# A change to a kernel

A Trainium2 kernel in raw Bass. Each change is traced through the code before it is run; then its result is given, and at the end why.

## The inputs

From the reference program:

~~~python
D_MODEL = 1024
BATCH = 1
SEQ = 128
DEPTH = 1
DEC_BATCH = 1
DEC_SEQ = 128
PAST_LEN = 128
GRID_W = 64
EPS = 1e-6
SSM_WIDTH = D_MODEL // 2
SSM_GROUP = 16
SSM_GROUPS = SSM_WIDTH // SSM_GROUP
SSM_STATE = 64
MLA_HEADS = 8
QK_NOPE = 64
QK_ROPE = 32
V_DIM = 64
Q_RANK = 384
KV_RANK = 256
MLA_WIDTH = MLA_HEADS * V_DIM
MIX_WIDTH = SSM_WIDTH + MLA_WIDTH
IN_WIDTH = SSM_WIDTH + Q_RANK + KV_RANK + QK_ROPE
IN_SPLITS = (SSM_WIDTH, SSM_WIDTH + Q_RANK, SSM_WIDTH + Q_RANK + KV_RANK)
ROPE_BASE = 10000.0
Q_BLOCK = 128
N_KEYS = 128
N_EXPERTS = N_KEYS * N_KEYS
PEER_HEADS = 8
PEER_TOPK = 16
KEY_DIM = 128
TOKEN_BLOCK = 128
kernel_name = "hymba_s5_mla_peer_prefix_dit"
F32 = jnp.float32
~~~

The reference program's inputs, by name, type and shape:

~~~text
x_prompt: float32 [1, 128, 1024]
x_sample: float32 [1, 128, 1024]
c: float32 [1, 1024]
cache_ckv: float32 [1, 1, 128, 256]
cache_krope: float32 [1, 1, 128, 32]
state_ssm: float32 [1, 1, 2, 2, 32, 64]
c_ctx: float32 [1024]
w_mod: float32 [1, 1024, 6144]
b_mod: float32 [1, 6144]
norm1: float32 [1, 1024]
w_in: float32 [1, 1024, 1184]
ssm_lam_re: float32 [1, 2, 32, 64]
ssm_lam_im: float32 [1, 2, 32, 64]
ssm_log_dt: float32 [1, 2, 32]
ssm_b_re: float32 [1, 2, 32, 64, 16]
ssm_b_im: float32 [1, 2, 32, 64, 16]
ssm_c_re: float32 [1, 2, 32, 16, 64]
ssm_c_im: float32 [1, 2, 32, 16, 64]
ssm_d: float32 [1, 512]
w_glu: float32 [1, 512, 512]
q_norm: float32 [1, 384]
w_uq: float32 [1, 384, 768]
kv_norm: float32 [1, 256]
w_uk: float32 [1, 256, 512]
w_uv: float32 [1, 256, 512]
w_out: float32 [1, 1024, 1024]
norm2: float32 [1, 1024]
w_query: float32 [1, 1024, 2048]
sub_keys: float32 [1, 8, 2, 128, 128]
u_table: float32 [1, 16384, 1024]
v_table: float32 [1, 16384, 1024]
final_norm: float32 [1024]
~~~

## The kernel

This version passes the check below. Parts that the changes do not touch are left out, as marked.

~~~python
import math
from contextlib import ExitStack
import numpy as np
import concourse.bass as bass
from concourse import mybir
F32 = mybir.dt.float32
U32 = mybir.dt.uint32
ALU = mybir.AluOpType
ACT = mybir.ActivationFunctionType
AX = mybir.AxisListType
P = 128
G = 2
D = 1024
KD = D // P
EPS = 1e-6
SSM = 512
# ... lines 17 to 19 left out
NC = SSM // P
# ... lines 21 to 25 left out
QKV = QR + ROPE + KVR
# ... lines 27 to 29 left out
PH, TOPK, NKEYS = 8, 16, 128
HI = PH * 2
PICKS = PH * TOPK
BATCH = 4
NB = PICKS // BATCH
NU = G * NB
DEEP = 12
SLOTS = 16
UNITS = 8
# ... lines 39 to 44 left out
LOW = -3.0e38
# ... lines 46 to 50 left out
PAGES += [(f"mod1.{k}", 1 + k % 3) for k in range(1, 8)] + [("glu", 3), ("out0.1", 1)]
PAGES += [("mod2a.0", 15), ("out1.1", 14), ("out0.0", 2), ("mod2a.1", 8), ("out1.0", 13), ("mod2a.2", 9), ("mod2a.3", 15), ("query0.0", 8), ("query0.1", 9)]
PAGES += [(f"mod2b.{i}", (15, 3)[i % 2]) for i in range(4)]
PAGES += [("query1.0", LATE2), ("query1.1", LATE), ("query2.0", 1), ("query2.1", 14), ("query3.0", 8), ("query3.1", 9)]
# ... lines 55 to 66 stand in the diff
        if pick in arriving:
            queue.insert(0, (arriving[pick], None))
        page_, prior = queue.pop(0)
        rows.append(page_)
# ... lines 71 to 73 left out
        if pick - 2 in ADDED:
            queue.append((rows[pick - 2], pick - 2))
        if pick not in ADDED and (page_ != 15 or pick >= 45):
            queue.append((page_, pick))
    return rows, before, uses
ADDED = [2, 5, 9, 13] + list(range(41, 96, 4))
# ... lines 80 to 103 left out
    for name, bank in order:
# ... lines 105 to 110 left out
def layer(nc, x_prompt, x_sample, consts_in, powers_in, w_mod01, w_mod2, b_mod, w_in_u, w_in_qkv, bmat, cmat,
# ... lines 112 to 115 left out
    ROW, ROW_BEFORE, ROW_USE = row_plan()
    with ExitStack() as ctx:
        def sb(name, shape, dt=F32):
            return ctx.enter_context(nc.sbuf_tensor(name, shape, dt))
        def sem(name):
            return ctx.enter_context(nc.semaphore(name))
# ... lines 122 to 128 left out
        mem = sb("mem", [P, MEM])
# ... lines 130 to 134 left out
        hT = sb("hT", [P, KD, G * P])
        mixT = hT
        modrow = sb("modrow", [P, 3, 512])
        brow = sb("brow", [P, 512])
        scol = sb("scol", [P, KD, 32])
        krope = sb("krope", [P, 3, ROPE])
        cqT1 = sb("cqT1", [P, QR])
        ones0 = sb("ones0", [P, 2 * SL])
# ... lines 143 to 149 stand in the diff
            cut[name] = consts[:, at:at + n]
            at += n
        ccol = cut["ccol"].rearrange("p (k g) -> p k g", k=KD)
        lam_sb, dcol, n1col, n2col, qncol, kvcol = (cut[k] for k in ("lam", "dcol", "n1col", "n2col", "qncol", "kvcol"))
# ... lines 154 to 159 left out
        def part(n):
            o[0] += n
            return small[:, o[0] - n:o[0]]
        msx, rstd = part(2), part(2)
        ms_a, rstd_a = part(4), part(4)
        ms_2, rstd_2 = part(2), part(2)
        ms_f, rstd_f = part(2), part(2)
        rad4 = part(DT)
        hlast = part(2 * DT)
        pair_sel = part(4)
        acol, bcol = part(G * KD).rearrange("p (g k) -> p g k", g=G), part(G * KD).rearrange("p (g k) -> p g k", g=G)
        mx, nb, rs, rr = part(8), part(8), part(8), part(8)
        dots, gel, wts = part(SLOTS), part(SLOTS), part(SLOTS)
        krt = part(2 * ROPE).rearrange("p (i a d) -> p i a d", i=2, a=1)
        ssum, rsum = part(2), part(2)
# ... lines 175 to 180 stand in the diff
            o[0] += n
            return mem[:, o[0] - n:o[0]]
        tops = part(64).rearrange("p (i n) -> p i n", i=4)
        topi = part(64).bitcast(U32).rearrange("p (i n) -> p i n", i=4)
        topf = part(64).rearrange("p (i n) -> p i n", i=4)
        best = part(UP).rearrange("p (a n) -> p a n", a=2)
        pos = part(UP).bitcast(U32).rearrange("p (a n) -> p a n", a=2)
# ... lines 188 to 255 left out
        side = modrow[:, 0:3:2, :]
        g2b = late[:, 2048:4096].rearrange("p (g n) -> p g n", g=G)
        fnb, out2 = late[:, 4096:5120], late[:, 5120:6144]
# ... lines 259 to 267 left out
        def row_of(pick):
            return page(ROW[pick])
        filled = [sem(f"bank{b}_filled") for b in range(8)]
        emptied = [sem(f"bank{b}_emptied") for b in range(8)]
        landed = {p: sem(f"page{p}_landed") for p in (0, 1, 2, 3, 4, 5, 6, 7, 8, 9, 13, 14, 15, LATE, LATE2)}
        uq_tail_in = sem("uq_tail_in")
        mod_used = sem("mod_used")
        consts_here, powers_in_, x_in, b_in, c_in, brow_in, late_in = (
            sem(n) for n in ("consts_here", "powers_here", "x_in", "b_in", "c_in", "brow_in", "late_in"))
        kvb_in, keys_in, fn_in, cache_in = (sem(n) for n in ("kvb_in", "keys_in", "fn_in", "cache_in"))
        act_step, dve_step, pool_step, pool_set = sem("act_step"), sem("dve_step"), sem("pool_step"), sem("pool_set")
        silu_ready, dt_ready, lrp_ready, mag_ready, arg_ready, sine_ready, coef_used = (
            sem(n) for n in ("silu_ready", "dt_ready", "lrp_ready", "mag_ready", "arg_ready", "sine_ready", "coef_used"))
        angle_ready, tab_ready, xpow_ready, x0_ready, lag0_ready, ypow_ready = (
            sem(n) for n in ("angle_ready", "tab_ready", "xpow_ready", "x0_ready", "lag0_ready", "ypow_ready"))
        sqx_ready, rstdx_ready, xn_ready = sem("sqx_ready"), sem("rstdx_ready"), sem("xn_ready")
        cols_ready, forward_done, ones_ready, h0_ready = sem("cols_ready"), sem("forward_done"), sem("ones_ready"), sem("h0_ready")
        x0_zeroed = sem("x0_zeroed")
        sqa_ready, rstda_ready, latent_ready, ckv_ready, krope_ready = (
            sem(n) for n in ("sqa_ready", "rstda_ready", "latent_ready", "ckv_ready", "krope_ready"))
        dec_ready, bu_ready, bu_used, prod_ready, v_ready, g_ready, qd_ready, qp_ready, last_ready = (
            sem(n) for n in ("dec_ready", "bu_ready", "bu_used", "prod_ready", "v_ready", "g_ready",
                             "qd_ready", "qp_ready", "last_ready"))
        sum_ready, out_used, cols2_ready, rootd_ready = (sem(n) for n in ("sum_ready", "out_used", "cols2_ready", "rootd_ready"))
        qkv_used, first_ready = sem("qkv_used"), sem("first_ready")
        ut_in, toep_in = ([sem(f"{n}_in{c}") for c in range(NC)] for n in ("ut", "toep"))
        y_ready, ysb_ready, ysh_ready, y_read, yg_ready, ygh_ready, ssm_ready = (
            sem(n) for n in ("y_ready", "ysb_ready", "ysh_ready", "y_read", "yg_ready", "ygh_ready", "ssm_ready"))
        q_ready, k_ready, nb_ready, exp_ready, rr_ready, probs_ready = (
            sem(n) for n in ("q_ready", "k_ready", "nb_ready", "exp_ready", "rr_ready", "probs_ready"))
        g1_ready, sq2_ready, rstd2_ready, h2_ready, g2_ready = (
            sem(n) for n in ("g1_ready", "sq2_ready", "rstd2_ready", "h2_ready", "g2_ready"))
        scores_ready, best_ready, gexp_ready, idx_ready, gates_ready = (
            sem(n) for n in ("scores_ready", "best_ready", "gexp_ready", "idx_ready", "gates_ready"))
        row_landed = {p: sem(f"row{p}_landed") for p in sorted(set(ROW))}
        dots_ready, gel_ready, wts_ready, diag_ready, row_free, row_added = (
# ... lines 304 to 309 stand in the diff
        def wait_filled(eng, name):
            b, n = plan[name]
            eng.wait_ge(filled[b], n)
        def wait_emptied(eng, name):
            b, n = plan[name]
            eng.wait_ge(emptied[b], n)
        def empties(ins, name):
            ins.then_inc(emptied[plan[name][0]], 1)
        def page_at(name):
            return PAGES[ORDER[name]][1]
        def weight(name, cols, k):
            return page(page_at(name))[:, 0:k * cols].rearrange("p (k n) -> p k n", k=k)
# ... lines 322 to 341 left out
        def _(sp):
            def wait_used(name):
                if name in MOD:
                    sp.wait_ge(mod_used, MOD.index(name) + 1)
                else:
                    wait_filled(sp, LAST_USE[name])
            def load(name):
                n, at_ = ORDER[name], page_at(name)
                prior = [p for p, where in PAGES[:n] if where == at_]
                if prior:
                    wait_used(prior[-1])
                src = SRC[name]
                sp.dma_start(page(at_)[:, 0:src.shape[1]], src).then_inc(landed[at_], 16)
            def inputs_to_chunks(c):
                wait_emptied(sp, f"u_{c}")
                for j in range(4):
                    sp.dma_start(ut[:, c, j, :], us[32 * j:32 * j + 32, :, c, :]).then_inc(ut_in[c], 16)
            def kernel_windows(c):
                wait_emptied(sp, "K")
                for j in range(4):
                    rows = kern[32 * j:32 * j + 32, c, :]
                    windows = bass.AP(rows.tensor, rows.offset, [list(rows.ap[0]), [SP_, STEP], [1, STEP * SP_]])
                    sp.dma_start(toep[:, c, j, :], windows).then_inc(toep_in[c], 16)
            sp.dma_start(consts[:, :], consts_in).then_inc(consts_here, 16)
            sp.dma_start(powers.rearrange("p a k -> p (a k)"), powers_in).then_inc(powers_in_, 16)
            sp.dma_start(bm.rearrange("p r a q -> p (r a q)"), bmat).then_inc(b_in, 16)
            for k in range(2):
                load(f"mod0.{k}")
            sp.dma_start(x[:, 0, :], x_prompt).then_inc(x_in, 16)
            sp.dma_start(x[:, 1, :], x_sample).then_inc(x_in, 16)
            for k in range(2, 6):
                load(f"mod0.{k}")
            sp.wait_ge(pool_set, 1)
            sp.dma_start(brow[0:12, :], b_mod).then_inc(brow_in, 16)
            load("mod0.6")
            load("mod0.7")
            sp.dma_start(cm.rearrange("p r a q -> p (r a q)"), cmat).then_inc(c_in, 16)
            load("in_u.0")
            load("in_u.1")
            sp.dma_start(krope[:, 1, :], cache_krope).then_inc(late_in, 16)
            wait_filled(sp, "xT_0_1")
            sp.dma_start(kvb, kv_norm.to_broadcast([P, KVR])).then_inc(kvb_in, 16)
# ... lines 384 to 388 left out
            load("mod1.2")
            sp.wait_ge(coef_used, 1)
            load("uq")
            sp.dma_start(page(0)[:, 1344:1728], w_uq[:, 1920:2304]).then_inc(uq_tail_in, 16)
            load("ukv")
            load("mod1.3")
            for c in range(NC):
# ... lines 396 to 409 stand in the diff
            sp.dma_start(att[1].ckvn[:, 0, :], cache_ckv).then_inc(cache_in, 16)
            load("mod2b.0")
            load("mod2b.1")
            load("query1.0")
            load("mod2b.2")
            sp.wait_ge(sq2_ready, 1)
            load("query1.1")
            load("mod2b.3")
            for n in range(ORDER["query2.0"], len(PAGES)):
# ... lines 419 to 427 stand in the diff
        @block.tensor
        def _(pe):
            def start(name):
                b, n = plan[name]
                if n > 1:
                    pe.wait_ge(emptied[b], n - 1)
                return psum[:, b, :]
            def finish(ins, name):
                ins.then_inc(filled[plan[name][0]], 1)
            def arrived(name):
                at_ = page_at(name)
                pe.wait_ge(landed[at_], 16 * sum(where == at_ for _, where in PAGES[:ORDER[name] + 1]))
# ... lines 440 to 444 left out
            def quad_step(q, k):
                name = f"mq{q}"
                out = start(name) if k == 0 else bank(name)
                arrived(f"mod{q}.{k}")
                w = weight(f"mod{q}.{k}", 512, 4)
                for j in range(4):
                    mm = pe.matmul(out[32 * j:32 * j + 32, :], scol[:, k, :], w[:, j, :], start=k == 0, stop=k == KD - 1,
                                   tile_position=(0, 32 * j))
                if k < KD - 1:
                    mm.then_inc(mod_used, 1)
                else:
                    finish(mm, name)
                    wait_filled(pe, name)
                    pe.sem_inc(mod_used, 1)
                if k == (KD - 3, 0)[q]:
                    bias(q, range(4))
# ... lines 461 to 520 left out
            def kernels():
                pe.wait_ge(x0_ready, 8)
                pe.wait_ge(lag0_ready, 2)
                pe.wait_ge(ypow_ready, 2)
                out = start("K")
                for c in range(NC):
                    for d, at_, lo, hi in ((0, 3, 0, 4), (1, 0, 2, 6)):
                        for r in range(2):
                            for j in range(4):
                                a, o_ = 8 * c + 4 * d + j, 112 * c + SP_ * at_
                                mm = pe.matmul(out[32 * j:32 * j + 32, o_:o_ + SP_ * (hi - lo)], x0[:, a, r, :],
                                               ypow[:, r, a, lo:hi, :].rearrange("p k q -> p (k q)"),
                                               start=c == 0 and d == 0 and r == 0, stop=c == NC - 1 and d == 1 and r == 1,
                                               tile_position=(0, 32 * j), skip_group_check=True)
                finish(mm, "K")
# ... lines 536 to 561 left out
            def y_carried(u, d):
                if d:
                    pe.wait_ge(forward_done, u + 1)
                else:
                    pe.wait_ge(sum_ready, 2 * u + 2)
                out = psum[:, 4 + u % 2, :]
                for j in range(4):
                    a = 4 * d + j
                    for r in range(2):
                        for e in range(2):
                            es, hs = side_of(e), side_of(e ^ d)
                            mm = pe.matmul(out[es, 64 * j:64 * j + 64], ypow[hs, r, 8 * u + a, 1:5, :].rearrange("p k q -> p (k q)"),
                                           chunks(view(u, r)[hs, a, :, 0:CHUNKS], d),
                                           start=False, stop=j == 3 and d == 1 and r == 1, tile_position=(hs.start, es.start))
                mm.then_inc(y_ready if d else forward_done, 1)
# ... lines 577 to 584 left out
            def latents(g, ks):
                if ks[0] == 0:
                    start(f"cq_{g}")
                    start(f"kv_{g}")
                out, out2_ = bank(f"cq_{g}"), bank(f"kv_{g}")
                for k in ks:
                    arrived(f"qkv.{k // 3}")
                    w = page(page_at(f"qkv.{k // 3}"))[:, QKV * (k % 3):QKV * (k % 3) + QKV]
                    mm = pe.matmul(out[:, 0:QR + ROPE], hT[:, k, P * g:P * g + P], w[:, 0:QR + ROPE], start=k == 0, stop=k == KD - 1)
                    if k == KD - 1:
                        finish(mm, f"cq_{g}")
                    mm = pe.matmul(out2_[:, 0:KVR], hT[:, k, P * g:P * g + P], w[:, QR + ROPE:QKV], start=k == 0, stop=k == KD - 1)
                    if k == KD - 1:
                        finish(mm, f"kv_{g}")
                    elif g and k % 3 == 2:
                        mm.then_inc(qkv_used, 1)
            def latents_turned(g):
                pe.wait_ge(latent_ready, g + 1)
                if g:
                    pe.wait_ge(cache_in, 16)
                a = att[g]
                transposes(f"cqT_{g}", [a.cqn[:, P * k:P * k + P] for k in range(3)])
                transposes(f"ckvT_{g}", [a.ckvn[:, b, P * k:P * k + P] for b in range(a.blocks) for k in range(2)])
            def attention_queries(g, q):
                wait_emptied(pe, f"cqT_{g}")
                arrived("uq")
                out = start(f"q_{g}_{q}")
                for k in range(3):
                    if q == 1 and k == 2:
                        pe.wait_ge(uq_tail_in, 16)
                        w = page(0)[:, 1344:1728]
                    else:
                        w = page(page_at("uq"))[:, 384 * (3 * q + k):384 * (3 * q + k) + 384]
                    mm = pe.matmul(out[:, 0:384], att[g].cqT[:, k, :], w, start=k == 0, stop=k == 2)
                finish(mm, f"q_{g}_{q}")
            def attention_keys(g, b, kinds):
                wait_emptied(pe, f"ckvT_{g}")
                arrived("ukv")
                w = weight("ukv", 512, 4)
                for m, kind in enumerate("kv"):
                    if kind in kinds:
                        out = start(f"{kind}{att[g].b0 + b}")
                        for k in range(2):
                            mm = pe.matmul(out, att[g].ckvT[:, b, k, :], w[:, 2 * m + k, :], start=k == 0, stop=k == 1)
                        finish(mm, f"{kind}{att[g].b0 + b}")
# ... lines 630 to 639 left out
            def attention_scores(g, q):
                a = att[g]
                first = a.per * q // 4
                wait_emptied(pe, f"qT_{g}_{first}")
                for b in range(a.blocks):
                    wait_emptied(pe, f"kT_{a.b0 + b}_{first}")
# ... lines 646 to 711 left out
            def queries(g, n, i):
                if i == 0:
                    for q in range(2):
                        wait_emptied(pe, f"h2T_{g}_{q}")
                    start(f"qry_{g}_{n}")
                mm = query_part(f"qry_{g}_{n}", g, n, i)
                if i == 3:
                    finish(mm, f"qry_{g}_{n}")
            def first_queries():
                name = "qry_0_0a"
                out = start(name)
                for q in range(2):
                    wait_emptied(pe, f"h2T_0_{q}")
                    arrived(f"query0.{q}")
                    w = weight(f"query0.{q}", 512, 4)
                    for i in range(2):
                        for k in range(4):
# ... lines 729 to 734 stand in the diff
                finish(query_part("qry_0_0b", 0, 0, 3), "qry_0_0b")
            def score_parts(name, n, parts):
                pe.wait_ge(keys_in, 16)
                out = start(name)
                for i in parts:
                    mm = pe.matmul(out[:, P * i:P * i + P], qryT[:, i, :], keys_sb[:, 4 * n + i, :], start=True, stop=True)
                finish(mm, name)
# ... lines 742 to 746 left out
                score_parts(f"sc_0_0{'ab'[half]}", 0, range(2 * half, 2 * half + 2))
            def accumulate(pick):
                g, first, last = pick // PICKS, pick % PICKS == 0, pick % PICKS == PICKS - 1
                if first:
# ... lines 751 to 760 stand in the diff
                elif g == 0:
                    wait_filled(pe, "acc_0_1")
                    pe.sem_inc(row_free, 1)
            pe.wait_ge(consts_here, 16)
            pe.wait_ge(silu_ready, 1)
            for k in range(6):
                quad_step(0, k)
# ... lines 768 to 779 left out
            input_projection(0)
            input_projection(1)
            input_projection(2)
            s5_in(0)
# ... lines 784 to 827 stand in the diff
            probs_turned(0, 1)
            wait_emptied(pe, "mq1")
            for half in range(2):
                spread_row("g1", 0, half)
# ... lines 832 to 849 left out
            pe.wait_ge(y_read, NC)
# ... lines 851 to 864 left out
            for pick in range(PICKS * G):
# ... lines 866 to 892 left out
                        out_projection(1, 0, range(4, 6))
                elif pick == 41:
                    out_projection(1, 0, range(6, 8), last=True)
# ... lines 896 to 902 stand in the diff
                    scores(0, 2)
                elif pick == 53:
                    normed_turned(1, 1)
                elif pick in (55, 56):
                    turned_back(1, pick - 55)
                elif pick in (57, 58, 59, 60):
                    queries(1, 0, pick - 57)
# ... lines 910 to 934 left out
        def _(act):
            n = [0]
            def step(ins):
                n[0] += 1
                ins.then_inc(act_step, 1)
                act.wait_ge(act_step, n[0])
# ... lines 941 to 948 left out
            def decays(u):
                if u >= 2:
                    act.wait_ge(g_ready, 2 * (u - 1))
                for a in range(8):
                    act.activation(dec[:, u % 2, a, :], ones0[:, :], ACT.Copy, scale=rad4[:, 8 * u + a:8 * u + a + 1]).then_inc(dec_ready, 1)
# ... lines 954 to 971 left out
            def latent_squares(g):
                for i, (name, width) in enumerate(((f"cq_{g}", QR), (f"kv_{g}", KVR))):
                    wait_filled(act, name)
                    act.activation(att[g].cqn[:, 0:width] if i == 0 else att[g].ckvn[:, g, :], bank(name)[:, 0:width], ACT.Square,
                                   accum_out=ms_a[:, 2 * g + i:2 * g + i + 1]).then_inc(sqa_ready, 1)
                act.copy(krope[:, 2 * g, :], bank(f"cq_{g}")[:, QR:QR + ROPE]).then_inc(krope_ready, 1)
            def latents_scaled(g):
# ... lines 979 to 983 left out
                empties(act.activation(a.ckvn[:, g, :], bank(f"kv_{g}")[:, 0:KVR], ACT.Copy,
                                       scale=rstd_a[:, 2 * g + 1:2 * g + 2]), f"kv_{g}")
# ... lines 986 to 1049 left out
            def y_evac(u):
                act.wait_ge(y_ready, u + 1)
# ... lines 1052 to 1056 left out
            def root_spread(g):
                act.wait_ge(rstd2_ready, g + 1)
                act.activation(root_diag[g], ident, ACT.Copy, scale=rstd_2[:, g:g + 1]).then_inc(rootd_ready, 1)
# ... lines 1060 to 1088 left out
            def soft_exp(found, lo, n_):
                act.wait_ge(best_ready, found)
                cut_ = gate[:, lo:lo + n_]
                act.activation(cut_, cut_, ACT.Exp).then_inc(gexp_ready, 1)
            def weigh(pick):
                slot, scalar = pick % DEEP, pick % SLOTS
                cut_ = slice(scalar, scalar + 1)
# ... lines 1096 to 1107 left out
                if pick - SLOTS in ADDED:
                    act.wait_ge(row_added, added_rank(pick - SLOTS))
                act.activation(wts[:, cut_], gel[:, cut_], ACT.Copy, scale=gate[:, pick:pick + 1]).then_inc(wts_ready, 1)
                if pick in ADDED:
                    return
                act.wait_ge(wts_ready, pick + 1)
                if pick >= DEEP and pick - DEEP not in ADDED:
                    act.wait_ge(row_free, summed_rank(pick - DEEP))
                act.activation(diag[:, slot, :], ident, ACT.Copy, scale=wts[:, cut_]).then_inc(diag_ready, 1)
# ... lines 1117 to 1125 left out
            act.activation(cang, cang, ACT.Sin, scale=-TWO_PI, bias=half_pi[:, :]).then_inc(sine_ready, 1)
# ... lines 1127 to 1130 left out
            for g in range(G):
                act.activation(h[:, g, :], x[:, g, :], ACT.Square, accum_out=msx[:, g:g + 1]).then_inc(sqx_ready, 1)
            act.wait_ge(rstdx_ready, 1)
            for g in range(G):
                act.activation(h[:, g, :], x[:, g, :], ACT.Copy, scale=rstd[:, g:g + 1]).then_inc(xn_ready, 1)
# ... lines 1136 to 1144 left out
            for r in range(2):
                act.activation(ypow[:, r, :, 0:6:5, :], cm[:, r, :, :].unsqueeze(2).to_broadcast([P, DT, 2, SP_]), ACT.Copy,
                               scale=1.0 - 2.0 * r).then_inc(lag0_ready, 1)
            act.wait_ge(angle_ready, 1)
            act.activation(tabs[:, 1, :, :], tabs[:, 1, :, :], ACT.Sin, scale=TWO_PI).then_inc(tab_ready, 1)
            input_evac(0)
            act.activation(tabs[:, 0, :, :], tabs[:, 0, :, :], ACT.Sin, scale=-TWO_PI, bias=half_pi[:, :]).then_inc(tab_ready, 1)
# ... lines 1152 to 1198 left out
            act.activation(ygh.rearrange("p g c t -> p c g t"), yT, ACT.Copy, scale=0.5).then_inc(ygh_ready, 1)
# ... lines 1200 to 1222 left out
            for pick in range(PICKS * G):
# ... lines 1224 to 1288 left out
                elif pick == 86:
                    scored(1, 3)
                elif pick in (104, 105, 106, 107):
                    spread_evac("g2", (pick - 104) // 2, pick % 2, g2b[:, (pick - 104) // 2, :], g2_ready)
# ... lines 1293 to 1298 stand in the diff
            def step(ins):
                n[0] += 1
                ins.then_inc(pool_step, 1)
                pool.wait_ge(pool_step, n[0])
# ... lines 1303 to 1313 left out
            def inverse_root(out, src, width, sem_, count, signal):
                pool.wait_ge(sem_, count)
                for lo, hi, w in width:
                    step(pool.tensor_scalar(src[:, lo:hi], src[:, lo:hi], 1.0 / w, EPS, ALU.mult, ALU.add))
                pool.tensor_tensor(out, src, half_neg[:, 0:src.shape[1]], ALU.pow).then_inc(signal, 1)
# ... lines 1319 to 1324 left out
            def s5_turns(u):
# ... lines 1326 to 1328 left out
                for r in range(2):
                    pool.wait_ge(qp_ready, 2 * u + 2)
                    pool.tensor_tensor(view(u, r), view(u, r), view(u, 2 + r), ALU.add).then_inc(sum_ready, 1)
            def s5_last(u):
                pool.wait_ge(sum_ready, 2 * u + 2)
                hl = hlast.rearrange("p (d r c j) -> p d r c j", d=2, r=2, c=NC)
                for r in range(2):
                    pool.tensor_copy(hl[:, :, r, u, :], view(u, r)[:, :, 0, CHUNKS].rearrange("p (d j) -> p d j", d=2)).then_inc(last_ready, 1)
            def available(page_, pick):
                if page_ == SPARE:
                    return
                if page_ == 15:
                    if pick < 45:
                        pool.wait_ge(mod_used, MOD.index("mod2b.2") + 1)
                    else:
                        wait_filled(pool, "at1")
                elif page_ == 3:
                    pool.wait_ge(mod_used, MOD.index("mod2b.3") + 1)
# ... lines 1347 to 1358 left out
            def gather(pick):
                if pick == 0:
                    pool.wait_ge(first_ready, 1)
                elif pick == 1 or pick % BATCH == 0:
                    pool.wait_ge(idx_ready, pick // BATCH + 1)
                if ROW_BEFORE[pick] is None:
                    available(ROW[pick], pick)
                elif ROW_BEFORE[pick] in ADDED:
# ... lines 1367 to 1372 stand in the diff
            for u in range(NC):
                if u + 1 < NC:
                    s5_sums(u + 1)
                if u == 1:
                    inverse_root(rstd_a[:, 0:2], ms_a[:, 0:2], [(0, 1, QR), (1, 2, KVR)], sqa_ready, 2, rstda_ready)
# ... lines 1378 to 1383 left out
            inverse_root(rstd_2[:, 0:1], ms_2[:, 0:1], [(0, 1, D)], sq2_ready, 1, rstd2_ready)
            for pick in range(PICKS * G):
                gather(pick)
                if pick == 4:
                    inverse_root(rstd_a[:, 2:4], ms_a[:, 2:4], [(0, 1, QR), (1, 2, KVR)], sqa_ready, 4, rstda_ready)
                if pick == 53:
# ... lines 1390 to 1396 stand in the diff
            def step(ins):
                n[0] += 1
                ins.then_inc(dve_step, 1)
                dve.wait_ge(dve_step, n[0])
            def tt(out, a, b, op):
                step(dve.tensor_tensor(out, a, b, op))
# ... lines 1403 to 1456 left out
            for r, op in ((0, ALU.subtract), (1, ALU.add)):
                tt(xrow[:, r], by_row(bm, r), steps_back(cre), ALU.mult)
                tt(sparer, by_row(bm, 1 - r), steps_back(cim), ALU.mult)
                ins = dve.tensor_tensor(xrow[:, r], xrow[:, r], sparer, op)
# ... lines 1461 to 1505 left out
            def s5_scans(u):
                dve.wait_ge(dec_ready, 8 * (u + 1))
                dve.wait_ge(h0_ready, 2 * u + 2)
                for r in range(2):
                    dve.wait_ge(v_ready, 2 * u + r + 1)
                    dve.tensor_tensor_scan(work[u][:, 2 * r + 1, :], dec[:, u % 2, :, :].rearrange("p a n -> p (a n)"),
                                           work[u][:, 2 * r, :], 0.0, ALU.mult, ALU.add).then_inc(g_ready, 1)
            def s5_turns(u):
                dve.wait_ge(g_ready, 2 * u + 2)
                dve.tensor_tensor(view(u, 0), view(u, 1), table(u, 0, 0, SL), ALU.mult).then_inc(qd_ready, 1)
                for g in range(G):
                    ins = dve.scalar_tensor_tensor(view(u, 2)[:, :, g, :], view(u, 3)[:, :, g, :], -1.0, tabs[:, 1, 8 * u:8 * u + 8, :],
                                                   ALU.mult, ALU.mult)
                ins.then_inc(qd_ready, 1)
            def skip(c):
                dve.wait_ge(ysh_ready, c + 1)
                for g in range(G):
                    ins = dve.scalar_tensor_tensor(yT[:, c, g, :].rearrange("p (n s) -> p n s", s=STEP),
# ... lines 1524 to 1527 left out
            def gated(g):
                dve.wait_ge(ygh_ready, 1)
                wait_emptied(dve, f"glu{g}")
                dve.scalar_tensor_tensor(ygh[:, 1, :, :] if g else mixT[:, 0:4, 0:P], th, 1.0, ygh[:, g, :, :],
                                         ALU.add, ALU.mult).then_inc(ssm_ready, 1)
# ... lines 1533 to 1546 left out
            def residual(g, half):
                name, cut_ = f"mix_{g}_{half}", slice(512 * half, 512 * half + 512)
# ... lines 1549 to 1574 left out
            def square_sum(g):
                dve.tensor_tensor_reduce(out=tmpB[g], in0=x[:, g, :], in1=x[:, g, :], scale=1.0, scalar=0.0,
                                         op0=ALU.mult, op1=ALU.add, accum_out=ms_2[:, g:g + 1]).then_inc(sq2_ready, 1)
# ... lines 1578 to 1598 left out
            def tables_second(heads):
# ... lines 1600 to 1603 left out
                pair = tops[:, tables].rearrange("p (a r) n -> p a r n", r=2)
# ... lines 1605 to 1611 left out
            def pairs_second(u, heads):
                lo, hi = heads
                top8([cand2[:, a, :] for a in range(hi - lo)], cand2, best[:, lo:hi], pos[:, lo:hi], 8)
                ins = dve.tensor_tensor(gates(u)[:, lo:hi], best[:, lo:hi], best[:, lo:hi, 0:1].to_broadcast([P, hi - lo, TOPK]),
# ... lines 1616 to 1629 left out
            def top8(rows, spare, out_v, out_i, first_):
                for r, row in enumerate(rows):
                    last = dve.max(out_v[:, r, first_:first_ + 8], row)
                step(last)
                for r, row in enumerate(rows):
                    last = dve.max_index(out_i[:, r, first_:first_ + 8], out_v[:, r, first_:first_ + 8], row)
                    if first_ == 0:
                        last = dve.match_replace(spare[:, r, :], out_v[:, r, 0:8], row, LOW)
# ... lines 1638 to 1640 left out
            def number(u, heads=(0, 2), ranks=(0, TOPK)):
# ... lines 1642 to 1657 left out
                step(dve.scalar_tensor_tensor(ids, numbers[:, lo:hi, 0, 0:m], float(NKEYS), numbers[:, lo:hi, 1, 0:m], ALU.mult, ALU.add))
                dve.sem_inc(idx_ready, (hi - lo) * m // BATCH)
            def normalise(u, part_, heads=(0, 2)):
                lo, hi = heads
                g_, n_ = gates(u)[:, lo:hi], hi - lo
                dve.wait_ge(gexp_ready, part_ + 1)
                step(dve.tensor_reduce(ssum[:, 0:n_], g_, AX.X, ALU.add))
# ... lines 1665 to 1675 stand in the diff
            def add_row(pick):
                rank = added_rank(pick)
                dve.wait_ge(wts_ready, pick + 1)
                row = row_of(pick)[:, D:2 * D].rearrange("p (a n) -> p a n", a=2)
                weight_ = wts[:, pick % SLOTS:pick % SLOTS + 1]
                if rank == 1:
                    ins = dve.tensor_scalar(side, row, weight_, None, ALU.mult)
                else:
# ... lines 1684 to 1711 stand in the diff
            s5_products(1)
            s5_scans(0)
            s5_turns(0)
            dve.scalar_tensor_tensor(yb_, yb_, -1.0, spare, ALU.mult, ALU.subtract).then_inc(ypow_ready, 1)
# ... lines 1716 to 1740 left out
            dve.scalar_tensor_tensor(first_idx, topi[:, 0, 0:1], float(NKEYS), topi[:, 1, 0:1], ALU.mult, ALU.add).then_inc(first_ready, 1)
# ... lines 1742 to 1747 left out
            for pick in range(PICKS * G):
# ... lines 1749 to 1768 left out
                    probs_scaled(1)
                elif pick == 44:
                    residual(1, 0)
                elif pick == 46:
# ... lines 1773 to 1781 stand in the diff
                    at_, left = divmod(pick - first_, every)
                    if left == 0 and 0 <= at_ < 10:
# ... lines 1784 to 1791 stand in the diff
    row = (np.arange(tokens) // grid).astype(np.float32)[:, None] * inv
    col = (np.arange(tokens) % grid).astype(np.float32)[:, None] * inv
    ang = np.concatenate([row, row, col, col], axis=-1)
    sign = np.where((np.arange(ROPE) // (ROPE // 4)) % 2 == 0, -1.0, 1.0)
    return np.stack([np.cos(ang), np.sin(ang) * sign], axis=1).astype(np.float32)
# ... lines 1797 to 1817 left out
    return np.eye(P, dtype=np.float32).reshape(P, 2, STEP, SP_).transpose(0, 2, 1, 3).reshape(P, P)
def modulation_steps(w):
    w = np.asarray(w).reshape(KD, P, 12, 512)
    first = w[:, :, 0:8].reshape(KD, P, 2, 2048).transpose(2, 0, 1, 3)
    last = w[:, :, 8:12].reshape(4, 2, P, 2, 2, 512).transpose(3, 0, 2, 1, 4, 5).reshape(2, 4, P, 2048)
# ... lines 1823 to 1827 left out
def kernel(**inputs):
# ... lines 1829 to 1845 left out
    arrays = {
# ... lines 1847 to 1850 left out
        "w_in_qkv": by_partition(np.concatenate([w_in[:, SSM:SSM + QR], w_in[:, SSM + QR + KVR:], w_in[:, SSM + QR:SSM + QR + KVR]],
                                                axis=1), QKV)[0],
# ... lines 1853 to 1872 left out
~~~

## The check

Each version is built for the chip and then run in the instruction-level simulator with its race detector on. The run must end, and the outputs must be finite and agree with the reference within bounds. A version can fail by a data race, a semaphore race, a deadlock, NaN or inf, wrong values, a read of memory that it has not written, or a refusal by the build. The simulator fills memory that was never written with NaN and refuses most reads of bytes that still belong to an earlier tile. The race detector takes semaphore waits and drains, with what follows from them, as order. Queue order serves between TensorE's matmuls and transposes, except in the row-tile case below; on another engine it does not order a compute instruction's write after an earlier compute instruction's read, whatever the distance. It also counts as data races, when nothing orders them, two engines on one PSUM bank and 32-partition quadrant, reads included; two matmuls from different row tiles of one tiling mode into one bank and quadrant; and two Pool instructions in which different Q7 cores both read or both write the same 16 partitions, the cores being counted from each operand's start partition. A wait on an engine's compute instruction covers its earlier compute instructions. Most reads of SBUF or PSUM bytes last written under another tensor's name are refused, padding included.

## Change 1, to the kernel above

~~~diff
--- before.py
+++ after.py
@@ -55,12 +55,13 @@
 ORDER = {name: n for n, (name, _) in enumerate(PAGES)}
 SCORED = [0, 0, 1, 2, 4, 5, 3, 6, 7]
 BY_TANH = [28, 29, 30, 31]
+LAST = PICKS * G - 1
 CUBE, ROOT = 0.044715, math.sqrt(2.0 / math.pi)
 FIRST_SEARCH = [15, 16, 17, 18, 20, 21, 22, 24, 25, 27]
 SEARCH = {2: (54, 1), 3: (77, 2)} | {u: (32 * u - 30, 2) for u in range(4, 8)}
 def row_plan():
     free = [SPARE, 15, 3, 4, 5, 2, 13]
-    arriving = {11: 0, 45: 15, 54: 6, 55: 7, 86: 1, 87: 14, 92: 8}
+    arriving = {11: 0, 45: 15, 54: 6, 55: 7, 89: 1, 90: 14, 97: 8}
     rows, before, uses, queue = [], [], [], [(p, None) for p in free]
     count = {}
     for pick in range(PICKS * G):
@@ -143,7 +144,7 @@
         half_neg = sb("half_neg", [P, 4])
         half_pi = sb("half_pi", [P, 1])
         consts = sb("consts", [P, sum(n for _, n in CONSTS)])
-        small = sb("small", [P, 819])
+        small = sb("small", [P, 821])
         psum = ctx.enter_context(nc.psum_tensor("psum", [P, 8, 512], F32))
         cut, at = {}, 0
         for name, n in CONSTS:
@@ -175,6 +176,7 @@
         idx = part(PICKS * G).bitcast(U32)
         gate = part(PICKS * G)
         first_idx = part(1).bitcast(U32)
+        last_idx = part(2).bitcast(U32)
         inner, half_dot = part(1), part(1)
         o = [12 * PAGE + DEEP * P]
         def part(n):
@@ -304,6 +306,9 @@
             sem(n) for n in ("dots_ready", "gel_ready", "wts_ready", "diag_ready", "row_free", "row_added"))
         sqf_ready, rstdf_ready, y_out_ready, stored = sem("sqf_ready"), sem("rstdf_ready"), sem("y_out_ready"), sem("stored")
         ckv_stored, ssm_stored = sem("ckv_stored"), sem("ssm_stored")
+        low_summed, low_squared, low_normed, low_out = sem("low_summed"), sem("low_squared"), sem("low_normed"), sem("low_out")
+        last_u_landed, last_idx_ready = sem("last_u_landed"), sem("last_idx_ready")
+        ms_low = msx[:, 0:1]
         block = ctx.enter_context(nc.Block())
         def bank(name):
             return psum[:, plan[name][0], :]
@@ -396,14 +401,16 @@
                 kernel_windows(c)
                 load(f"mod1.{4 + c}")
             load("glu")
-            load("out0.1")
+            sp.wait_ge(last_ready, 2 * 2)
+            sp.wait_ge(y_ready, 2)
+            load("out1.1")
             sp.wait_ge(last_ready, 2 * NC)
             load("mod2a.0")
-            sp.wait_ge(y_ready, 2)
-            load("out1.1")
+            load("out0.1")
+            sp.wait_ge(y_ready, NC)
+            load("mod2a.1")
             load("out0.0")
-            sp.wait_ge(y_ready, NC)
-            for n in range(ORDER["mod2a.1"], ORDER["mod2b.0"]):
+            for n in range(ORDER["mod2a.1"] + 1, ORDER["mod2b.0"]):
                 load(PAGES[n][0])
             sp.dma_start(page(10), keys).then_inc(keys_in, 16)
             wait_filled(sp, "at0")
@@ -419,9 +426,11 @@
                 load(PAGES[n][0])
             sp.wait_ge(best_ready, 8)
             sp.dma_start(fnb, final_norm.to_broadcast([P, D])).then_inc(fn_in, 16)
-            for g, y in enumerate((y_prompt, y_sample)):
-                sp.wait_ge(y_out_ready, g + 1)
-                sp.dma_start(y, h[:, g, :]).then_inc(stored, 16)
+            sp.wait_ge(y_out_ready, 1)
+            sp.dma_start(y_prompt, h[:, 0, :]).then_inc(stored, 16)
+            sp.wait_ge(low_out, 1)
+            sp.wait_ge(y_out_ready, 2)
+            sp.dma_start(y_sample, h[:, 1, :]).then_inc(stored, 16)
             sp.wait_ge(stored, 2 * 16)
             sp.wait_ge(ckv_stored, 2 * 16)
             sp.wait_ge(ssm_stored, 16)
@@ -729,6 +738,16 @@
                             mm = pe.matmul(out[:, P * i:P * i + P], w[:, k, P * i:P * i + P], hT[:, 4 * q + k, 0:P],
                                            start=q == 0 and i == 0 and k == 0, stop=q == 1 and i == 1 and k == 3)
                 finish(mm, name)
+            def third_queries(q, pair):
+                out = bank("qry_0_2") if q or pair else start("qry_0_2")
+                arrived(f"query2.{q}")
+                w = weight(f"query2.{q}", 512, 4)
+                for i in (2 * pair, 2 * pair + 1):
+                    for k in range(4):
+                        mm = pe.matmul(out[:, P * i:P * i + P], w[:, k, P * i:P * i + P], hT[:, 4 * q + k, 0:P],
+                                       start=q == 0 and i == 0 and k == 0, stop=q == 1 and i == 3 and k == 3)
+                if q and pair:
+                    finish(mm, "qry_0_2")
             def second_queries():
                 start("qry_0_0b")
                 query_part("qry_0_0b", 0, 0, 2)
@@ -751,10 +770,13 @@
                     for half in range(2):
                         start(f"acc_{g}_{half}")
                 pe.wait_ge(diag_ready, summed_rank(pick))
-                for half in range(2):
+                if pick == LAST:
+                    pe.wait_ge(row_landed[ROW[pick]], 16 * ROW_USE[pick])
+                for half in range(1 if pick == LAST else 0, 2):
+                    ends = pick == LAST - 1 if g == 1 and half == 0 else last
                     mm = pe.matmul(bank(f"acc_{g}_{half}"), diag[:, pick % DEEP, :],
-                                   row_of(pick)[:, D + 512 * half:D + 512 * half + 512], start=first, stop=last)
-                    if last:
+                                   row_of(pick)[:, D + 512 * half:D + 512 * half + 512], start=first, stop=ends)
+                    if ends:
                         finish(mm, f"acc_{g}_{half}")
                 if not last:
                     mm.then_inc(row_free, 1)
@@ -784,44 +806,46 @@
             input_projection(3)
             s5_in(1)
             input_weights(2)
+            latents(0, (0, 1))
             input_weights(3)
-            latents(0, (0, 1))
+            latents(0, (2,))
             s5_in(2)
-            latents(0, (2, 3, 4, 5, 6, 7))
+            latents(0, (3, 4, 5))
             quad_step(1, 0)
+            kernels()
+            latents(0, (6, 7))
             s5_in(3)
-            kernels()
             quad_step(1, 1)
             quad_step(1, 2)
-            latents_turned(0)
             y_local(0)
             y_carried(0, 0)
-            attention_queries(0, 0)
+            quad_step(1, 3)
             y_carried(0, 1)
             y_local(1)
+            latents_turned(0)
+            quad_step(1, 4)
+            attention_queries(0, 0)
             y_carried(1, 0)
-            quad_step(1, 3)
-            y_carried(1, 1)
             pe.wait_ge(bu_used, NC)
             attention_queries(0, 1)
+            y_carried(1, 1)
+            quad_step(1, 5)
+            attention_keys(0, 0, "kv")
             y_spread(0)
             y_spread(1)
-            attention_keys(0, 0, "kv")
-            quad_step(1, 4)
             queries_turned(0)
             keys_turned(0, 0)
             y_local(2)
             y_carried(2, 0)
-            quad_step(1, 5)
+            quad_step(1, 6)
             y_carried(2, 1)
             attention_scores(0, 0)
             attention_scores(0, 1)
             y_local(3)
             y_carried(3, 0)
-            quad_step(1, 6)
+            quad_step(1, 7)
             y_carried(3, 1)
             y_spread(2)
-            quad_step(1, 7)
             y_spread(3)
             pair_step("a", 0)
             probs_turned(0, 0)
@@ -896,7 +920,7 @@
                 elif pick in (42, 43):
                     out_projection(1, 1, range(2 * pick - 80, 2 * pick - 78), last=pick == 43)
                 elif pick in (47, 48, 49, 50):
-                    queries(0, 2, pick - 47)
+                    third_queries((pick - 47) // 2, (pick - 47) % 2)
                 elif pick == 51:
                     normed_turned(1, 0)
                 elif pick == 52:
@@ -1293,6 +1317,11 @@
                 for u, (first_, every) in SEARCH.items():
                     if pick == first_ + 9 * every:
                         soft_exp(2 * u + 2, UP * u, UP)
+            act.wait_ge(low_summed, 1)
+            act.activation(h[:, 1, 0:512], x[:, 1, 0:512], ACT.Square, accum_out=ms_low).then_inc(low_squared, 1)
+            act.wait_ge(low_normed, 1)
+            act.wait_ge(rstdf_ready, 2)
+            act.activation(h[:, 1, 0:512], out2[:, 0:512], ACT.Copy, scale=rstd_f[:, 1:2]).then_inc(low_out, 1)
         @block.gpsimd
         def _(pool):
             n = [0]
@@ -1367,6 +1396,14 @@
                     pool.wait_ge(row_added, added_rank(ROW_BEFORE[pick]))
                 else:
                     pool.wait_ge(row_free, summed_rank(ROW_BEFORE[pick]))
+                if pick == LAST:
+                    halves_of_rows = uv_table.rearrange("n (s d) -> (n s) d", s=2)
+                    pool.wait_ge(last_idx_ready, 2)
+                    pool.indirect_dma_start(row_of(pick)[:, 0:D], None, halves_of_rows,
+                                            bass.IndirectOffsetOnAxis(ap=last_idx[:, 0:1], axis=0)).then_inc(last_u_landed, 16)
+                    pool.indirect_dma_start(row_of(pick)[:, D:2 * D], None, halves_of_rows,
+                                            bass.IndirectOffsetOnAxis(ap=last_idx[:, 1:2], axis=0)).then_inc(row_landed[ROW[pick]], 16)
+                    return
                 pool.indirect_dma_start(row_of(pick), None, uv_table,
                                         bass.IndirectOffsetOnAxis(ap=idx[:, pick:pick + 1] if pick else first_idx, axis=0)).then_inc(row_landed[ROW[pick]], 16)
             s5_sums(0)
@@ -1390,7 +1427,11 @@
                     inverse_root(rstd_2[:, 1:2], ms_2[:, 1:2], [(0, 1, D)], sq2_ready, 2, rstd2_ready)
                 if pick == 4 * (NB + 8):
                     inverse_root(rstd_f[:, 0:1], ms_f[:, 0:1], [(0, 1, D)], sqf_ready, 1, rstdf_ready)
-            inverse_root(rstd_f[:, 1:2], ms_f[:, 1:2], [(0, 1, D)], sqf_ready, 2, rstdf_ready)
+            pool.wait_ge(low_squared, 1)
+            step(pool.tensor_scalar(ms_low, ms_low, 1.0 / D, EPS, ALU.mult, ALU.add))
+            pool.wait_ge(sqf_ready, 2)
+            step(pool.tensor_scalar(ms_f[:, 1:2], ms_f[:, 1:2], 1.0 / D, ms_low, ALU.mult, ALU.add))
+            pool.tensor_tensor(rstd_f[:, 1:2], ms_f[:, 1:2], half_neg[:, 0:1], ALU.pow).then_inc(rstdf_ready, 1)
         @block.vector
         def _(dve):
             n = [0]
@@ -1665,11 +1706,18 @@
                 step(dve.reciprocal(rsum[:, 0:n_], ssum[:, 0:n_]))
                 step(dve.tensor_tensor(g_, g_, rsum[:, 0:n_].unsqueeze(2).to_broadcast([P, n_, TOPK]), ALU.mult))
                 dve.sem_inc(gates_ready, n_ * BATCH)
+            def last_row_halves():
+                dve.wait_ge(idx_ready, NU)
+                for i in range(2):
+                    dve.tensor_scalar(last_idx[:, i:i + 1], idx[:, LAST:LAST + 1], 2.0, float(i), ALU.mult, ALU.add).then_inc(last_idx_ready, 1)
             def product(pick):
                 slot, row = pick % SLOTS, row_of(pick)
                 if pick % PICKS == 0:
                     dve.wait_ge(h2_ready, pick // PICKS + 1)
-                dve.wait_ge(row_landed[ROW[pick]], 16 * ROW_USE[pick])
+                if pick == LAST:
+                    dve.wait_ge(last_u_landed, 16)
+                else:
+                    dve.wait_ge(row_landed[ROW[pick]], 16 * ROW_USE[pick])
                 dve.tensor_tensor_reduce(out=row[:, 0:D], in0=row[:, 0:D], in1=h[:, pick // PICKS, :],
                                          scale=1.0, scalar=0.0, op0=ALU.mult, op1=ALU.add,
                                          accum_out=dots[:, slot:slot + 1]).then_inc(dots_ready, 1)
@@ -1684,28 +1732,48 @@
                     dve.wait_ge(row_added, rank - 1)
                     ins = dve.scalar_tensor_tensor(side, row, weight_, side, ALU.mult, ALU.add)
                 ins.then_inc(row_added, 1)
-            def add_experts(g):
-                dve.wait_ge(g2_ready, 2 * g + 2)
+            def prompt_experts():
+                dve.wait_ge(g2_ready, 2)
                 for half in range(2):
-                    name, cut_ = f"acc_{g}_{half}", slice(512 * half, 512 * half + 512)
+                    name, cut_ = f"acc_0_{half}", slice(512 * half, 512 * half + 512)
                     wait_filled(dve, name)
-                    if g == 0:
-                        dve.wait_ge(row_added, len(ADDED))
-                        empties(dve.tensor_tensor(out2[:, cut_], bank(name), side[:, half, :], ALU.add), name)
-                        wait_emptied(dve, name)
-                        tt(out2[:, cut_], out2[:, cut_], g2b[:, g, cut_], ALU.mult)
-                    else:
-                        empties(dve.tensor_tensor(out2[:, cut_], bank(name), g2b[:, g, cut_], ALU.mult), name)
-                        wait_emptied(dve, name)
-                    tt(x[:, g, cut_], x[:, g, cut_], out2[:, cut_], ALU.add)
-                dve.tensor_tensor_reduce(out=out2, in0=x[:, g, :], in1=x[:, g, :], scale=1.0, scalar=0.0,
-                                         op0=ALU.mult, op1=ALU.add, accum_out=ms_f[:, g:g + 1]).then_inc(sqf_ready, 1)
-                dve.wait_ge(sqf_ready, g + 1)
-            def finish_group(g):
-                dve.wait_ge(rstdf_ready, g + 1)
+                    dve.wait_ge(row_added, len(ADDED))
+                    empties(dve.tensor_tensor(out2[:, cut_], bank(name), side[:, half, :], ALU.add), name)
+                    wait_emptied(dve, name)
+                    tt(out2[:, cut_], out2[:, cut_], g2b[:, 0, cut_], ALU.mult)
+                    tt(x[:, 0, cut_], x[:, 0, cut_], out2[:, cut_], ALU.add)
+                dve.tensor_tensor_reduce(out=out2, in0=x[:, 0, :], in1=x[:, 0, :], scale=1.0, scalar=0.0,
+                                         op0=ALU.mult, op1=ALU.add, accum_out=ms_f[:, 0:1]).then_inc(sqf_ready, 1)
+                dve.wait_ge(sqf_ready, 1)
+            def finish_prompt():
+                dve.wait_ge(rstdf_ready, 1)
                 dve.wait_ge(fn_in, 16)
-                dve.scalar_tensor_tensor(h[:, g, :], x[:, g, :], rstd_f[:, g:g + 1], fnb,
-                                         ALU.mult, ALU.mult).then_inc(y_out_ready, 1)
+                dve.scalar_tensor_tensor(h[:, 0, :], x[:, 0, :], rstd_f[:, 0:1], fnb, ALU.mult, ALU.mult).then_inc(y_out_ready, 1)
+            def sample_half(half):
+                name, cut_ = f"acc_1_{half}", slice(512 * half, 512 * half + 512)
+                dve.wait_ge(g2_ready, 4)
+                wait_filled(dve, name)
+                empties(dve.tensor_tensor(out2[:, cut_], bank(name), g2b[:, 1, cut_], ALU.mult), name)
+                wait_emptied(dve, name)
+                tt(x[:, 1, cut_], x[:, 1, cut_], out2[:, cut_], ALU.add)
+            def finish_sample():
+                low = row_of(LAST)[:, D:D + 512]
+                dve.wait_ge(g2_ready, 4)
+                dve.wait_ge(row_landed[ROW[LAST]], 16 * ROW_USE[LAST])
+                tt(low, low, g2b[:, 1, 0:512], ALU.mult)
+                sample_half(0)
+                dve.wait_ge(wts_ready, LAST + 1)
+                dve.scalar_tensor_tensor(x[:, 1, 0:512], low, wts[:, LAST % SLOTS:LAST % SLOTS + 1], x[:, 1, 0:512],
+                                         ALU.mult, ALU.add).then_inc(low_summed, 1)
+                sample_half(1)
+                high = x[:, 1, 512:D]
+                dve.tensor_tensor_reduce(out=out2[:, 512:D], in0=high, in1=high, scale=1.0, scalar=0.0,
+                                         op0=ALU.mult, op1=ALU.add, accum_out=ms_f[:, 1:2]).then_inc(sqf_ready, 1)
+                dve.wait_ge(low_summed, 1)
+                dve.wait_ge(fn_in, 16)
+                dve.tensor_tensor(out2[:, 0:512], x[:, 1, 0:512], fnb[:, 0:512], ALU.mult).then_inc(low_normed, 1)
+                dve.wait_ge(rstdf_ready, 2)
+                dve.scalar_tensor_tensor(h[:, 1, 512:D], high, rstd_f[:, 1:2], fnb[:, 512:D], ALU.mult, ALU.mult).then_inc(y_out_ready, 1)
             s5_products(0)
             tt(spare, mat(cm, 0), lag_im, ALU.mult)
             dve.sem_inc(coef_used, 1)
@@ -1773,9 +1841,9 @@
                     residual(1, 1)
                     square_sum(1)
                 elif pick == PICKS + 23:
-                    add_experts(0)
+                    prompt_experts()
                 elif pick == PICKS + 51:
-                    finish_group(0)
+                    finish_prompt()
                 if pick in (26, 27, 28, 29):
                     softmax_max(1, pick - 26)
                 for u, (first_, every) in SEARCH.items():
@@ -1784,8 +1852,9 @@
                         search(u, at_)
                     elif pick == first_ + 9 * every + 2:
                         normalise(u, u + 1)
-            add_experts(1)
-            finish_group(1)
+                        if u == UNITS - 1:
+                            last_row_halves()
+            finish_sample()
 def rope_tables(tokens=P, grid=64, base=10000.0):
     half = ROPE // 2
     inv = (1.0 / (np.float32(base) ** (np.arange(0, half, 2, dtype=np.float32) / np.float32(half)))).astype(np.float32)
~~~

### Trace

1. The hunks in order.
   - Constants: `LAST` = 255. Pages 1, 14 and 8 reach the row rotation at picks 89, 90 and 97 instead of 86, 87 and 92.
   - `small` 819 to 821 columns; `last_idx` takes 2.
   - Six semaphores; `ms_low = msx[:, 0:1]`.
   - SP: `out1.1` (page 14), `mod2a.0` (15), `out0.1` (1), `mod2a.1` (8), `out0.0` (2) are reordered, with changed waits. The sample store also waits for `low_out`.
   - PE: new `third_queries`; `accumulate` splits the last pick; the S5, latent and attention calls are reordered; picks 47-50 use `third_queries`.
   - ACT: tail squares and scales the low half of sample x.
   - Pool: the last gather splits in two; new final inverse root.
   - DVE: `last_row_halves`, `product(LAST)`, and a new sample tail.

2. Space. `small` grows from 3276 to 3284 bytes per partition. The two `part(2)` columns match 821 - 819. Six semaphores on roughly 150 stay under the 256 on the core, of which some are reserved. Closed.

3. Row plan. The queue starts with 7 pages and each pick pops one and returns one, added picks returning theirs two picks later, so later arrivals do not empty it. The arriving pages become available later than before, which only relaxes `available`. Closed.

4. SP page order. `load` finds the prior user in `PAGES` for the same page and `arrived` counts the same list. The five moved names are on pages 14, 15, 1, 8 and 2, all different, so no page's own order changes. `range(ORDER["mod2a.1"] + 1, ORDER["mod2b.0"])` skips only what is already loaded: nothing is missed or loaded twice.

5. Is page 14 overwritten early? `out1.1` followed `last_ready >= 8` and `y_ready >= 2`; now `last_ready >= 4` and `y_ready >= 2`. Those cover the state of units 0 and 1 in `s5_last` and `y_carried(1, 1)`. The map of page 14 onto S5 buffers is left out. If it holds only a unit 0 or 1 work buffer the two waits suffice. `out0.1` and `out0.0` wait for more than before, and `mod2a.1` still follows `y_ready >= NC`.

6. Do SP and PE wait in a circle? `mod1.4` to `mod1.7` are on pages 2, 3, 1, 2, with priors `mod1.1`, `.2`, `.3`, `.4`. `y_local(1)` needs `kernel_windows(1)`, behind the load of `mod1.4`, which needs quad 1 of the PE, already past. `y_local(3)` needs windows 3, behind `mod1.6`, which needs quad 3, past. `quad_step(1, 7)` needs `mod1.7`, which needs quad 4, past. `glu` on page 3 needs quad 5; `y_ready` 2 comes from `y_carried(1, 1)`, whose predecessors need neither. `out0.0` needs quad 7, now before `y_carried(3, 1)`. No cycle.

7. `kernels()` now precedes the end of latents and `s5_in(3)`. Its second `ypow_ready` follows `s5_products(1)`, `s5_scans(0)` and `s5_turns(0)` on DVE, which need units 0 and 1 only; `s5_in(2)` was issued already. Pool waits for `sqa_ready` 2 only at u = 1, after its sums for unit 0. The bank list is left out, so whether K and the unit 3 input share a bank in the old order cannot be read. The `bu_used >= NC` wait moved before `y_carried(1, 1)`; it needs DVE products of unit 3, and no printed line makes those depend on `y_ready` 2.

8. `latents(0, ks)` is called with (0,1), (2), (3,4,5), (6,7): k = 0 starts and k = 7 finishes, every k once. Its weights wait through `arrived`, and hT is covered by the earlier projections on PE.

9. `third_queries(q, pair)` runs (0,0), (0,1), (1,0), (1,1). The first matmul alone has start; the other column blocks find clear bits and overwrite, then q = 1 adds, as the Trainium skill states on PSUM. Stop and `finish` fall on the last matmul. Waits for hT were taken by `first_queries` on the same queue. `query2.1` on page 14 needs the end of `out1.1`, used by pick 43. Closed.

10. The index halves. `last_row_halves` runs at pick 194 + 18 + 2 = 214, after the last search step at 212, and waits for `idx_ready` 64, the total the gathers use. Values 2·idx + i reach at most 32767, exact in fp32. `(n s) d` puts the first D columns at row 2n and the second at 2n+1. Pool waits for `last_idx_ready` 2. Right.

11. Last row landing. U adds to `last_u_landed`, V to `row_landed`. `product` waits for the first; PE and `finish_sample` wait for `row_landed` at `16 * ROW_USE`, since the first no longer implies V. Both DMAs follow the same reuse wait. Closed.

12. Accumulation. At pick 254 half 0 ends and adds to filled; half 1 does not stop and carries `row_free`. At 255 only half 1 runs and finishes. The missing low contribution is `low * g2b * wts`, added to x by DVE: (acc + w·v)·g2 is preserved. DVE writes `row[:, D:D+512]` while PE may read D+512 onward: disjoint. The banks of the two accumulators differ, both being open at once over full width.

13. DVE tail. `wts_ready` 256 precedes the read of slot 15. `out2[:, 0:512]` is last read by a stepped `tt` before it is rewritten. `sample_half(1)` uses columns 512 up, disjoint from the unwaited `low_summed` operation. The final write of `h[:, 1, 512:D]` follows the reads of `product(255)`, whose dots led ACT to the awaited `wts_ready`. Ordered.

14. ACT tail. Its Square overwrites `h[:, 1, 0:512]`, read by product 255; the `low_summed` wait covers that earlier DVE instruction. The second write waits for `rstdf_ready` 2, which follows `low_squared` on Pool. `out2` is read after `low_normed`. SP stores after `low_out` and `y_out_ready` 2.

15. Pool tail. Low sum/D + EPS, then high sum/D + that value: EPS once, both operations stepped. `rstdf_ready` reaches 2 by one increment. `msx` is long unused, ordered by the chain of readiness waits.

16. Weighing. The printed new accesses close. What remains is hidden layout: the bank order behind the reordered PE calls (a deadlock if wrong) and page 14's overlay (a race if wrong). The riskiest printed access is the DVE's in-place write to the last V row, closed by `dve.wait_ge(row_landed[ROW[LAST]], 16 * ROW_USE[LAST])` and by PE skipping half 0. The forecast is a pass.

Verdict before the run: it passes the check (chance of passing: 73 in 100).

### Result

The version passed the check. It also gave the right result on a Trainium2 chip.

## Why change 1 passed

A near version failed with a data race:

~~~text
RaceCondition: Single-core race (core 0)
WRITE(mem) without proper synchronization with prior op READ(mem) which is Pool instruction #35, but this WRITE is only synchronized with Pool instructions through #34. The current op is SDMA packets on HWDGE queue of SP (qSPDynamicHW) engines 0,1,2,3,4,5,6,7,8,9,10,11,12,13,14,15 (#66 on engine 0).
Prior Instruction I-5309 :  PL TensorCopy wait:S[sum_ready]>=4 out=[dt.float32@small_set+56:[[821, 128], [32, 2], [1, 4]]] in=[dt.float32@mem_set+28896:[[34112, 128], [66, 8]]]  update:S[last_ready]++1
[cut]
~~~

From that version to this one:

~~~diff
--- before.py
+++ after.py
@@ -402,4 +402,5 @@
                 load(f"mod1.{4 + c}")
             load("glu")
+            sp.wait_ge(last_ready, 2 * 2)
             sp.wait_ge(y_ready, 2)
             load("out1.1")
~~~

The most fragile place is the earlier load of `out1.1` into page 14. Before the change, SP passed `last_ready >= 2 * NC` and `y_ready >= 2` first. Now only `sp.wait_ge(last_ready, 2 * 2)` and `sp.wait_ge(y_ready, 2)` stand before it.

The near version lacks the first of these. Its message names a Pool TensorCopy that waits `S[sum_ready]>=4`, reads `mem` and increments `last_ready`. That is `s5_last(1)`: 4 is 2·1 + 2. The output `small+56` fits: with `DT` = 32 (its line is left out, but `rad4` is read at `8 * u + a` for four units) the printed parts put `hlast` at column 52, and u = 1, r = 0 adds 4. The writer is an SP DMA over unit 1's state. It is `out1.1`: the added wait orders only the loads after it, and the next one, `mod2a.0`, already stands behind `last_ready >= 2 * NC`.

`y_ready` 2 comes from PE's `y_carried(1, 1)`. Behind it stands `y_carried(1, 0)`, which waits for the Pool additions through `sum_ready` 4. It says nothing of the Pool copies issued after them, hence "only synchronized with Pool instructions through #34" while the copy is #35.

Each `s5_last` adds 2 to `last_ready`, so 4 means the copies of units 0 and 1 are done. PE's reads are covered by `y_ready`. The message, with the check's rule that only waits and drains order engines, decides it.

The trace in hindsight. The forecast was right. Step 5 decided it: it named both waits and said they cover `s5_last` and `y_carried(1, 1)`, but left the map of page 14 open. The near message settles that the load meets a unit 1 buffer, and the clean run settles step 16's two doubts for the simulator: bank order and page 14's overlay.

Step 3 is false in "each pick pops one and returns one": `page_ != 15 or pick >= 45` keeps page 15 out. Pick 1 takes it, and it comes back only through `arriving` at 45.

Steps 5 and 7 rested on left-out layout and bank lines, and step 13 partly on ACT lines that are left out.

To carry over. When a DMA into overlaid memory is moved earlier, list every engine that reads the old bytes and find a wait for each. A matmul's semaphore that follows a Pool addition does not cover Pool copies issued after that addition.
